# A change to a kernel

A Trainium2 kernel in raw Bass. Each change is traced through the code before it is run; then its result is given, and at the end why.

## The inputs

From the reference program:

~~~python
D_MODEL = 1024
BATCH = 1
SEQ = 256
DEPTH = 1
M_HEADS = 4
M_DQK = 128
M_DV = 128
M_CHUNK = 64
CONV_W = 4
F_HEADS = 8
F_DH = 64
Q_BLOCK = 128
N_EXPERTS = 32
TOP_K = 4
D_FF = D_MODEL
SWIGLU_ALPHA = 1.702
SWIGLU_LIMIT = 7.0
MOE_BLOCK = 256
DN_ALPHA = (2.0 * DEPTH) ** 0.25
DN_BETA = (8.0 * DEPTH) ** -0.25
LN_EPS = 1e-5
M_W = M_HEADS * M_DV
F_W = F_HEADS * F_DH
MQK_W = 2 * M_HEADS * M_DQK
MQK_OFF = 0
MV_OFF = MQK_OFF + MQK_W
MO_OFF = MV_OFF + M_W
MI_OFF = MO_OFF + M_W
MF_OFF = MI_OFF + M_HEADS
FQ_OFF = MF_OFF + M_HEADS
FK_OFF = FQ_OFF + F_W
FV_OFF = FK_OFF + F_W
FF_OFF = FV_OFF + F_W
GM_OFF = FF_OFF + F_HEADS
GF_OFF = GM_OFF + D_MODEL
IN_COLS = GF_OFF + D_MODEL
SPLIT_IDX = (MV_OFF, MO_OFF, MI_OFF, MF_OFF, FQ_OFF, FK_OFF, FV_OFF, FF_OFF, GM_OFF, GF_OFF)
kernel_name = "hybrid_mlstm_fox_moe_deepnorm"
_drawn_inputs = setup_inputs
def setup_inputs(seed: int = 0) -> dict:
    key = jax.random.key(seed)
    ks = jax.random.split(key, 20)
    L, D, E, F = DEPTH, D_MODEL, N_EXPERTS, D_FF
    def nrm(k, shape, scale):
        return jax.random.normal(k, shape, jnp.float32) * scale
    col_scale = np.ones((IN_COLS,), np.float32)
    col_scale[MV_OFF:MV_OFF + M_W] = DN_BETA
    col_scale[FV_OFF:FV_OFF + F_W] = DN_BETA
    b_off = np.zeros((IN_COLS,), np.float32)
    b_off[MF_OFF:MF_OFF + M_HEADS] = np.linspace(3.0, 6.0, M_HEADS)
    b_off[FF_OFF:FF_OFF + F_HEADS] = np.linspace(1.0, 5.0, F_HEADS)
    x = nrm(ks[0], (BATCH, SEQ, D), 1.0)
    w_in = nrm(ks[1], (L, D, IN_COLS), D ** -0.5) * jnp.asarray(col_scale)
    b_in = nrm(ks[2], (L, IN_COLS), 0.02) + jnp.asarray(b_off)
    m_conv_w = nrm(ks[3], (L, CONV_W, MQK_W), CONV_W ** -0.5)
    m_conv_b = nrm(ks[4], (L, MQK_W), 0.02)
    m_norm_g = 1.0 + nrm(ks[5], (L, M_W), 0.02)
    w_bm = nrm(ks[6], (L, M_W, D), DN_BETA * M_W ** -0.5)
    w_bf = nrm(ks[7], (L, F_W, D), DN_BETA * F_W ** -0.5)
    w_o = nrm(ks[8], (L, D, D), DN_BETA * D ** -0.5)
    ln1_g = 1.0 + nrm(ks[9], (L, D), 0.02)
    ln1_b = nrm(ks[10], (L, D), 0.02)
    w_router = nrm(ks[11], (L, D, E), D ** -0.5)
    b_router = nrm(ks[12], (L, E), 0.01)
    w_gu = nrm(ks[13], (L, E, D, 2 * F), DN_BETA * D ** -0.5)
    b_gu = nrm(ks[14], (L, E, 2 * F), 0.02)
    w_dn = nrm(ks[15], (L, E, F, D), DN_BETA * F ** -0.5)
    b_dn = nrm(ks[16], (L, E, D), 0.02)
    ln2_g = 1.0 + nrm(ks[17], (L, D), 0.02)
    ln2_b = nrm(ks[18], (L, D), 0.02)
    return {"x": x, "w_in": w_in, "b_in": b_in, "m_conv_w": m_conv_w, "m_conv_b": m_conv_b,
            "m_norm_g": m_norm_g, "w_bm": w_bm, "w_bf": w_bf, "w_o": w_o,
            "ln1_g": ln1_g, "ln1_b": ln1_b, "w_router": w_router, "b_router": b_router,
            "w_gu": w_gu, "b_gu": b_gu, "w_dn": w_dn, "b_dn": b_dn,
            "ln2_g": ln2_g, "ln2_b": ln2_b}
def setup_inputs(seed=0):
    import zlib
    import numpy as np
    out = dict(_drawn_inputs(seed))
    spreads = {}
    factors = {'m_conv_b': 8.0,
     'm_norm_g': 31.057,
     'b_router': 6.943,
     'b_gu': 8.0,
     'b_dn': 6.31,
     'ln2_g': 23.808,
     'ln2_b': 24.01,
     'w_bf': 3.361}
    for name, (base, spread) in spreads.items():
        noise = np.random.default_rng([zlib.crc32(name.encode()), seed]).standard_normal(out[name].shape)
        drawn = base * np.exp(spread * noise) if base else spread * noise
        out[name] = __import__('jax').numpy.asarray(drawn.astype(out[name].dtype))
    for name, factor in factors.items():
        out[name] = (out[name] * factor).astype(out[name].dtype)
    return out
~~~

## The kernel

This version passes the check below. Parts that the changes do not touch are left out, as marked.

~~~python
from contextlib import ExitStack
import concourse.bass as bass
from concourse import mybir
F32 = mybir.dt.float32
BF16 = mybir.dt.bfloat16
F32R = mybir.dt.float32r
I32 = mybir.dt.int32
U32 = mybir.dt.uint32
ALU = mybir.AluOpType
ACT = mybir.ActivationFunctionType
AX = mybir.AxisListType
P = 128
D = 1024
T = 256
TT = T // P
KC = D // P
M_HEADS, M_D = 4, 128
F_HEADS, F_D = 8, 64
CONV_W = 4
E = 32
TOP_K = 4
D_FF = 1024
SLOTS = 64
MAX_ITEMS = T * TOP_K // SLOTS + E - 1
ITEMS = MAX_ITEMS + 1
GATHER_FIRST = 7
ALPHA = 2.0 ** 0.25
LN_EPS = 1e-5
SW_ALPHA, SW_LIMIT = 1.702, 7.0
NEG = -1e30
MQK, MV, MO, MI, MF, FQ, FK, FV, FF, GM, GF = 0, 1024, 1536, 2048, 2052, 2056, 2568, 3080, 3592, 3600, 4624
GROUPS = [MQK, MQK + 512, MV, FQ, FK, FV, MO, GM, GM + 512, GF, GF + 512]
TOKEN_MAJOR = {2, 5}
W_B0, W_B1, W_O0, W_O1, WO_MID = 11, 12, 13, 14, 15
RAW_REGIONS = 3
REGIONS = 6
RWORDS = KC * 512
ARENA = 9372
SLOT_WORDS = 2 * D_FF
SLOTS_E = 12
HALF = SLOTS_E // 2
THIRD = HALF * SLOT_WORDS
GU_SLOTS = KC
SPLITS = 4
TAIL = ["Y0", "Y1", "Y2", "O0", "Y3", "O1", "Y4", "O2", "Y5", "O3", "Y6", "Y7", "O4", "O5", "O6", "O7"]
TAIL_AT = 4 * len(GROUPS)
N_SPLIT = TAIL_AT + len(TAIL)
BLOCK_UNIT, BLOCK_BANK = [], []
# ... lines 49 to 55 left out
def tail_unit(name):
    return TAIL_AT + TAIL.index(name)
def last_unit(n):
    return 4 * n + 3 if n < 11 else tail_unit({W_B0: "Y3", W_B1: "Y7", W_O0: "O3", W_O1: "O7"}[n])
UNITS = [(1, [2 * u, 2 * u + 1]) for u in range(4)] + [(0, [0, 1, 2, 3]), (0, [4, 5, 6, 7])]
STEPS = [
# ... lines 62 to 64 left out
V_STEPS = [
# ... lines 66 to 68 left out
PARAM_ROWS = dict(mqk=0, mo=8, fq=12, fk=16, gm=20, gf=28, cw=36, cb=68, ng=76)
N_PARAM = 80
def build(nc, x, w_in, b_in, m_conv_w, m_conv_b, m_norm_g, w_bm, w_bf, w_o, ln1_g, ln1_b,
          w_router, b_router, w_gu, b_gu, w_dn, b_dn, ln2_g, ln2_b, out):
    with ExitStack() as ctx:
        def sb(name, shape, dt=F32):
            return ctx.enter_context(nc.sbuf_tensor(name, shape, dt))
        def sem(name):
            return ctx.enter_context(nc.semaphore(name))
        bank = [ctx.enter_context(nc.psum_tensor(f"bank{b}", [P, 512], F32)) for b in range(8)]
        with ExitStack() as early:
            early.enter_context(nc.sbuf_tensor("below_split", [P, 2 * THIRD], F32))
            split = early.enter_context(nc.sbuf_tensor("split", [P, THIRD], F32R))
        with ExitStack() as early:
            early.enter_context(nc.sbuf_tensor("below_heads", [P, THIRD - 4096], F32))
            heads_split = early.enter_context(nc.sbuf_tensor("heads_split", [P, 4096], F32R))
        ring = sb("ring", [P, 3 * THIRD])
        first = ring[:, 0:THIRD]
        arena = sb("arena", [P, ARENA])
        place, at = [first], [0]
        def parts(words, n, t):
            w = n * t
            return [words[:, k * w:(k + 1) * w].rearrange("p (b t) -> p b t", t=t) for k in range(2)]
        x_hi, x_lo = parts(split[:, 0:2 * KC * T], KC, T)
        y_hi, y_lo = x_hi, x_lo
        w_split = [split[:, 2 * KC * T + 2 * KC * P * k:2 * KC * T + 2 * KC * P * (k + 1)] for k in range(SPLITS)]
        wo_mid = sb("wo_mid", [P, 2 * D])
        hm_hi, hm_lo = parts(heads_split[:, 0:2048], 4, T)
        hf_hi, hf_lo = parts(heads_split[:, 2048:4096], 4, T)
        def region(n):
            o = THIRD + (n % RAW_REGIONS) * RWORDS
            return ring[:, o:o + RWORDS]
        def raw_pieces(k):
# ... lines 102 to 113 left out
        def split_pieces(k, part):
            w = w_split[k % SPLITS][:, part * KC * P:(part + 1) * KC * P]
            if k < TAIL_AT and k // 4 in TOKEN_MAJOR:
                return [w.rearrange("p (c n) -> p c n", n=512)]
            if k < TAIL_AT or TAIL[k - TAIL_AT][0] == "Y":
                return [w.rearrange("p (c n) -> p c n", n=P)]
            return [w]
        def slot(half, k):
            o = half % 3 * THIRD + k % HALF * SLOT_WORDS
            return ring[:, o:o + SLOT_WORDS]
        h = sb("h", [P, TT, D])
# ... lines 125 to 137 left out
        def take(words):
            at[0] += words
            return place[0][:, at[0] - words:at[0]]
        pt_words = take(6 * 512)
        PT = pt_words.rearrange("p (u n) -> p u n", n=512)
# ... lines 143 to 159 left out
        hfT = fqT
        assert at[0] == 4 * SLOT_WORDS
        qk = take(2048).rearrange("p (b t) -> p b t", t=T)
        fkz = take(2048).rearrange("p (b t) -> p b t", t=T)
        assert at[0] == THIRD
        place[0], at[0] = arena, 0
        ln_g, ln_b = wo_mid[:, 0:D], wo_mid[:, D:2 * D]
        moe_at = at[0]
        gm = take(2048).rearrange("p (b t) -> p b t", t=T)
        gf = take(2048).rearrange("p (b t) -> p b t", t=T)
        mo = take(1024).rearrange("p (b t) -> p b t", t=T)
        hmT = mo
        hT = gf
        moe_end, route_at = at[0], at[0]
        vm = take(TT * M_HEADS * (M_D + 1)).rearrange("p (a h d) -> p a h d", a=TT, h=M_HEADS)
        fv = take(TT * 512).rearrange("p (a n) -> p a n", a=TT)
# ... lines 176 to 178 left out
        row_mid = take(T).bitcast(BF16)
        route_end = at[0]
        rowpack = take(T)
        upad = take(2 * (T + 4)).rearrange("p (b t) -> p b t", b=2)
# ... lines 183 to 185 left out
        rrec = small[:, 64:96]
        msum = small[:, 96:128]
        hstat = small[:, 128:128 + 16]
        hrstd = small[:, 144:152]
        rden = small[:, 152:160]
        bn6 = small[:, 160:160 + 24]
        lstat = small[:, 184:184 + 4]
        lrstd = small[:, 188:190]
        colT = take(TT * 64).rearrange("p (a r) -> p a r", a=TT)
        em = take(8).rearrange("p (a h) -> p a h", a=TT)
        assert at[0] <= ARENA, at[0]
        at[0] = moe_at
        xgT = take(512).rearrange("p (c s) -> p c s", s=SLOTS)
        glu, sig, lin, half_act, act = (take(512) for _ in range(5))
        actT = take(512).rearrange("p (c s) -> p c s", s=P)
        ydn = take(512)
        pick = take(TT * SLOTS).rearrange("p (a s) -> p a s", a=TT)
        gated = take(TT * P).rearrange("p (a s) -> p a s", a=TT)
        gatedT = take(TT * P).rearrange("p (a t) -> p a t", a=TT)
        selb_w = take(SLOTS // 2)
        assert at[0] <= moe_end
        selb = selb_w.bitcast(BF16)[0:96, :]
        at[0] = route_at
        lg = take(TT * E).rearrange("p (a e) -> p a e", a=TT)
        br = take(E)
        top8 = take(TT * 8).rearrange("p (a k) -> p a k", a=TT)
        idx8 = take(TT * 8).rearrange("p (a k) -> p a k", a=TT)
        idxf = take(TT * 8).rearrange("p (a k) -> p a k", a=TT)
        ntop = take(2)
        gsum = take(2)
        mask = take(TT * E).rearrange("p (a e) -> p a e", a=TT)
        gexp = take(TT * E).rearrange("p (a e) -> p a e", a=TT)
        gpg = take(TT * 64).rearrange("p (a r) -> p a r", a=TT)
        gpgT = take(T).rearrange("p (a t) -> p a t", a=TT)[0:64]
        iota_e = take(E)
        iota_slot = take(SLOTS)
        iota_item = take(ITEMS)
        item_off = take(ITEMS)
        cnt = take(1)
        nb = take(1)
        st_col = take(1)
        start_sb = take(E)
        ownT = take(ITEMS)
        own = take(ITEMS)
        local = take(TT * ITEMS).rearrange("p (a i) -> p a i", a=TT)
        igate = take(TT * ITEMS).rearrange("p (a i) -> p a i", a=TT)
        slot1 = take(TT * E).rearrange("p (a e) -> p a e", a=TT)
        assert at[0] <= route_end, (at[0], route_end)
        mask3 = sb("mask3", [P, TT, 3, E], BF16)
        nbb = sb("nbb", [96, 1], BF16)
        nbB = sb("nbB", [32, P], BF16)
        table = upad.rearrange("p b t -> p (b t)")[0:1, :].bitcast(I32)
        items_end = table[:, 0:E + 1]
        last_item = table[:, E + 1:2 * E + 1]
        x_in = sem("x_in"); wg_in = sem("wg_in"); par_in = sem("par_in"); gb_in = sem("gb_in")
        bias_in = sem("bias_in"); vb_in = sem("vb_in"); wr_in = sem("wr_in"); br_in = sem("br_in")
        ln1_in = sem("ln1_in"); ln2_in = sem("ln2_in")
        blk_in = [sem(f"blk_in{n}") for n in range(16)]
        half_in = [sem(f"half_in{b}") for b in range(2)]
        hi_sb = sem("hi_sb"); lo_sb = sem("lo_sb"); unit_used = sem("unit_used")
        slot_in = [sem(f"slot_in{k}") for k in range(SLOTS_E)]
        out_done = sem("out_done")
        consts = sem("consts"); pool_chain = sem("pool_chain"); wg_zero = sem("wg_zero")
# ... lines 249 to 256 left out
        x_hi_sb = sem("x_hi_sb"); x_lo_sb = sem("x_lo_sb"); xT_a = sem("xT_a"); hf_hi_sb = sem("hf_hi_sb")
        hf_lo_sb = sem("hf_lo_sb"); hm_hi_sb = sem("hm_hi_sb"); hm_lo_sb = sem("hm_lo_sb"); par_sb = sem("par_sb"); u_sb = sem("u_sb"); qk_sb = sem("qk_sb")
        proj_sb = sem("proj_sb"); logexp = sem("logexp"); z_sb = sem("z_sb"); rows_sb = sem("rows_sb")
        col_sb = sem("col_sb"); em_sb = sem("em_sb"); row3_sb = sem("row3_sb"); conv_sb = sem("conv_sb"); tap_sb = sem("tap_sb"); csig = sem("csig")
        max_sb = sem("max_sb"); exp_sb = sem("exp_sb"); prob_sb = sem("prob_sb"); PT_sb = sem("PT_sb")
        hf_sb = sem("hf_sb"); dec_sb = sem("dec_sb"); ptm_sb = sem("ptm_sb"); num_sb = sem("num_sb")
        hvar = sem("hvar"); heads_stat = sem("heads_stat"); hstd = sem("hstd"); hn_sb = sem("hn_sb"); gates_sig = sem("gates_sig"); hm_sb = sem("hm_sb")
        y_sb = sem("y_sb"); y_sum = sem("y_sum"); y_hi_sb = sem("y_hi_sb"); var1 = sem("var1"); std1 = sem("std1"); h1_sb = sem("h1_sb")
        hT_a = sem("hT_a"); lgmax = sem("lgmax"); gexp_sb = sem("gexp_sb")
        mask_sb = sem("mask_sb"); nb_sb = sem("nb_sb"); gpg_sb = sem("gpg_sb"); gpgT_sb = sem("gpgT_sb"); own_sb = sem("own_sb")
        tables = sem("tables")
        v_chain = sem("v_chain"); a_chain = sem("a_chain")
        pick_sb = sem("pick_sb"); gated_sb = sem("gated_sb"); selb_sb = sem("selb_sb")
        glu_sb = sem("glu_sb"); sig_sb = sem("sig_sb"); act_sb = sem("act_sb"); moe_v = sem("moe_v")
        xg_sb = sem("xg_sb"); actT_sb = sem("actT_sb"); gatedT_sb = sem("gatedT_sb"); ydn_sb = sem("ydn_sb")
        var2 = sem("var2"); std2 = sem("std2"); fin_sb = sem("fin_sb")
        def chunks(w):
            return w.rearrange("(c p) n -> p c n", p=P)
        def rows(v):
            return v.rearrange("(r p) -> r p", p=P)
        win = w_in[0]
        bin_ = b_in[0]
        block = ctx.enter_context(nc.Block())
        @block.sync
        def _(sp):
            for tt in range(TT):
                sp.dma_start(h[:, tt, :], x[0, tt * P:(tt + 1) * P, :]).then_inc(x_in, 16)
            def load_block(n):
                if n == WO_MID:
                    sp.dma_start(wo_mid[:, :].rearrange("p (c n) -> p c n", n=D), chunks(w_o[0][512:768, :])).then_inc(blk_in[n], 16)
                elif n == W_O1:
# ... lines 288 to 325 left out
            def load_when_split(n):
                sp.wait_ge(lo_sb, last_unit(n - RAW_REGIONS) + 1)
                load_block(n)
# ... lines 329 to 333 left out
            sp.dma_start(br, b_router[0:1, :].to_broadcast([P, E])).then_inc(br_in, 16)
            def load_slot(k, e, half):
                dst = slot(half, k)
                if k < GU_SLOTS:
                    src = w_gu[0, e, k * P:(k + 1) * P, :] if isinstance(e, int) else \
                        w_gu[0][bass.ds(e, 1), k * P:(k + 1) * P, :].rearrange("a p n -> p (a n)")
                    sp.dma_start(dst, src).then_inc(slot_in[k], 16)
                else:
                    f0 = (k - GU_SLOTS) * 2 * P
                    src = chunks(w_dn[0, e, f0:f0 + 2 * P, :]) if isinstance(e, int) else \
                        w_dn[0][bass.ds(e, 1), f0:f0 + 2 * P, :].rearrange("a (c p) n -> p (a c) n", p=P)
                    sp.dma_start(dst.rearrange("p (c n) -> p c n", n=D), src).then_inc(slot_in[k], 16)
# ... lines 346 to 371 left out
            sp.wait_ge(tables, 1)
            def load_half(e, loaded, first, half, e_last):
                last = sp.value_load(last_item[0:1, bass.ds(e_last, 1)], min_val=0, max_val=MAX_ITEMS - 1)
                for k in range(first, first + HALF):
                    sp.wait_ge(slot_in[k], loaded)
                for k in range(first, first + HALF):
                    sp.wait_ge(released, last * SLOTS_E + ((k + HALF) % SLOTS_E + 1))
                    load_slot(k, e, half)
# ... lines 380 to 394 left out
            def link(ins):
                count[0] += 1
                ins.then_inc(pool_chain, 1)
                pool.wait_ge(pool_chain, count[0])
# ... lines 399 to 455 left out
        def _(pe):
            def transposes(src, banks, done, idn=ident):
                for g in range(4):
                    for c in range(2):
                        for tt in range(TT):
                            last = pe.transpose(bank[banks[g]][:, (c * TT + tt) * P:(c * TT + tt + 1) * P],
                                                src[:, tt, (2 * g + c) * P:(2 * g + c + 1) * P], idn[:, :])
                    last.then_inc(done, 1)
            def keep_busy(n, b):
                for _ in range(n):
                    pe.matmul(bank[b][:, 0:P], identb[:, :], ones_b[:, :], start=True, stop=True)
# ... lines 467 to 469 left out
            def product(out, stationary, moving, start, stop):
                (s_hi, s_lo), (m_hi, m_lo) = stationary, moving
                pe.matmul(out, s_hi, m_hi, start=start, stop=False)
                pe.matmul(out, s_hi, m_lo, start=False, stop=False)
                return pe.matmul(out, s_lo, m_hi, start=False, stop=stop)
# ... lines 475 to 536 left out
            def turn(u):
                pe.wait_ge(prob_sb, u + 1)
                if u >= 2:
                    pe.wait_ge(PT_sb, u - 1)
                for j in range(4):
                    last = pe.transpose(bank[4 + u % 2][:, j * P:(j + 1) * P], pr[:, u % 2, j * P:(j + 1) * P], ident[:, :])
                last.then_inc(T_ps, 1)
# ... lines 544 to 557 left out
            def decay(hd):
# ... lines 559 to 568 left out
                pe.matmul(bank[3][:, 0:T], qk[:, 4 + hd, 0:P], qk[:, hd, :], start=True, stop=True)
                pe.matmul(bank[3][:, T:T + P], qk[:, 4 + hd, P:T], qk[:, hd, P:T], start=True, stop=True).then_inc(B_ps, 1)
            def numerators(hd):
                pe.wait_ge(ptm_sb, hd + 1)
                if hd < 2:
                    pe.wait_ge(PT_sb, 5 + hd)
                if hd >= 2:
                    pe.wait_ge(num_sb, hd - 1)
                o = bank[4 + hd % 2]
                w = ptm[:, hd % 2, :]
                pe.matmul(o[:, 0:M_D + 1], w[:, 0:P], vm[:, 0, hd, :], start=True, stop=True)
                pe.matmul(o[:, T:T + M_D + 1], w[:, P:T], vm[:, 0, hd, :], start=True, stop=False)
                pe.matmul(o[:, T:T + M_D + 1], w[:, T:T + P], vm[:, 1, hd, :], start=False, stop=True).then_inc(N_ps, 1)
            kinds = {"S": scores, "T": turn, "V": values, "B": decay, "N": numerators}
            for k, steps in enumerate(STEPS):
# ... lines 584 to 609 left out
            def mix(c, tt, j):
                w = [split_pieces(tail_unit(f"O{c}"), part)[0][:, j * 512:(j + 1) * 512] for part in range(2)]
                return product(bank[2 * tt + j][:, :], [y[:, c, tt * P:(tt + 1) * P] for y in (y_hi, y_lo)], w,
                               c == 0, c == KC - 1)
            def mix_both(c):
                if c == 0:
                    pe.wait_ge(proj_sb, 32)
                    pe.wait_ge(hm_sb, 2)
                pe.wait_ge(lo_sb, tail_unit(f"O{c}") + 1)
                pe.wait_ge(y_sb, c + 1)
                for tt in range(TT):
                    for j in range(2):
                        last = mix(c, tt, j)
                last.then_inc(unit_used, 1)
# ... lines 624 to 654 left out
            def open_sums(tt):
                for j in range(2):
                    pe.matmul(bank[4 + 2 * tt + j][:, :], aident[:, :], h[:, tt, j * 512:(j + 1) * 512],
                              start=True, stop=False, skip_group_check=True)
            open_sums(0)
            keep_busy(10, 2)
            for tt in range(TT):
                pe.wait_ge(mask_sb, tt + 1)
                pe.matmul(bank[3][0:96, 0:1], mask3[:, tt, :, :].rearrange("p g e -> p (g e)"), ones_b[:, 0:1],
                          start=(tt == 0), stop=(tt == TT - 1)).then_inc(cnt_ps, 1)
            pe.matmul(bank[2][:, 0:E], below[:, :], mask3[:, 0, 0, :], start=True, stop=True)
            pe.matmul(bank[2][:, E:2 * E], ones_b[:, :], mask3[:, 0, 0, :], start=True, stop=False)
            pe.matmul(bank[2][:, E:2 * E], below[:, :], mask3[:, 1, 0, :], start=False, stop=True).then_inc(cnt_ps, 1)
            open_sums(1)
            keep_busy(6, 0)
            pe.wait_ge(nb_sb, 1)
            pe.matmul(bank[1][0:96, 1:2], upto3[:, :, :].rearrange("p g e -> p (g e)"), nbb[0:32, :], start=True, stop=True)
            pe.matmul(bank[3][0:1, 0:E], nbb[0:32, :], upto3[:, 0, :], start=True, stop=True)
            pe.matmul(bank[0][:, 0:E], nbB[:, :], start64[:, :], start=True, stop=True).then_inc(end_ps, 1)
            keep_busy(6, 2)
            pe.wait_ge(gpg_sb, 1)
# ... lines 676 to 681 left out
            for tt in range(TT):
                pe.matmul(bank[1][:, tt * ITEMS:(tt + 1) * ITEMS], gpgT[0:32, tt, :], own[0:32, :], start=True, stop=True)
                last = pe.matmul(bank[2][:, tt * ITEMS:(tt + 1) * ITEMS], gpgT[32:64, tt, :], own[32:64, :],
                                 start=True, stop=True)
            last.then_inc(item_ps, 1)
            def gather(chunks=range(KC)):
                for c in chunks:
                    for tt in range(TT):
                        last = pe.matmul(bank[3][:, c * SLOTS:(c + 1) * SLOTS], h[:, tt, c * P:(c + 1) * P],
                                         pick[:, tt, :], start=(tt == 0), stop=(tt == TT - 1))
                if chunks[-1] == KC - 1:
                    last.then_inc(xg_ps, 1)
            def scatter(tile_done=None):
                for tt in range(TT):
                    for j in range(2):
                        last = pe.matmul(bank[4 + 2 * tt + j][:, :], gatedT[64 * j:64 * j + 64, tt, :],
                                         ydn[64 * j:64 * j + 64, :], start=False, stop=False, skip_group_check=True)
                    if tile_done is not None:
                        last.then_inc(tile_done, 1)
            pe.wait_ge(tables, 1)
            n = pe.value_load(items_end[0:1, E:E + 1], min_val=E, max_val=MAX_ITEMS)
            keep_busy(20, 3)
            pe.wait_ge(pick_sb, 1)
            gather()
            pe.wait_ge(xg_ps, 1)
            keep_busy(12, 0)
            def expert(e, third):
                begin, end = (pe.value_load(items_end[0:1, bass.ds(e + k, 1)], min_val=k, max_val=MAX_ITEMS) for k in range(2))
                with pe.Fori(begin, end) as i:
                    pe.wait_ge(xg_sb, i + 1)
                    pe.wait_ge(actT_sb, i + 1)
                    pe.wait_ge(gatedT_sb, i + 1)
                    for k in range(GU_SLOTS):
                        if k == GU_SLOTS // 2:
                            pe.wait_ge(ydn_sb, i + 1)
                            scatter()
                        pe.wait_ge(slot_in[k], e * 16 + 16)
                        for b in range(2):
                            for j in range(2):
                                o = D_FF * b + 512 * j
                                last = pe.matmul(bank[b][64 * j:64 * j + 64, :], xgT[:, k, :], slot(2 * third + k // HALF, k)[:, o:o + 512],
                                                 start=(k == 0), stop=(k == GU_SLOTS - 1))
                        last.then_inc(released, 1)
                        if k == GU_SLOTS - 2:
                            pe.wait_ge(selb_sb, i + 1)
                            for b in range(2):
                                for j in range(2):
                                    o = D_FF * b + 512 * j
                                    pe.matmul(bank[b][64 * j:64 * j + 64, :], selb, bias3[:, o:o + 512],
                                              start=False, stop=False)
                    pe.wait_ge(pick_sb, i + 2)
                    gather(range(GATHER_FIRST))
                    pe.wait_ge(act_sb, i + 1)
                    for q in range(4):
                        last = pe.transpose(bank[0][:, q * P:(q + 1) * P], act[:, q * P:(q + 1) * P], ident[:, :])
                    last.then_inc(tr_ps, 1)
                    gather(range(GATHER_FIRST, KC))
                    pe.wait_ge(gated_sb, i + 1)
                    for tt in range(TT):
                        last = pe.transpose(bank[1][:, tt * P:(tt + 1) * P], gated[:, tt, :], ident[:, :])
                    last.then_inc(gates_ps, 1)
                    for j in range(2):
                        o = 2 * D + 512 * j
                        pe.matmul(bank[2][64 * j:64 * j + 64, :], selb, bias3[:, o:o + 512], start=True, stop=False)
                    pe.wait_ge(actT_sb, i + 2)
                    for k in range(GU_SLOTS, SLOTS_E):
                        pe.wait_ge(slot_in[k], e * 16 + 16)
                        for c in range(2):
                            f = 2 * (k - GU_SLOTS) + c
                            for j in range(2):
                                last = pe.matmul(bank[2][64 * j:64 * j + 64, :],
                                                 actT[:, f % 4, 64 * (f // 4):64 * (f // 4) + 64],
                                                 slot(2 * third + k // HALF, k)[:, c * D + 512 * j:c * D + 512 * j + 512],
                                                 start=False, stop=(f == KC - 1))
                        last.then_inc(released, 1)
            with pe.Fori(0, E // 3) as t:
                for step in range(3):
                    expert(t * 3 + step, step)
            for e in range(E - E % 3, E):
                expert(e, e % 3)
            pe.wait_ge(ydn_sb, n + 1)
            scatter(final_ps)
        @block.scalar
        def _(sc):
            count = [0]
            def link(ins):
                count[0] += 1
                ins.then_inc(a_chain, 1)
                sc.wait_ge(a_chain, count[0])
            def split_high(k):
                n, pieces = raw_pieces(k)
                if n == 0:
                    sc.wait_ge(half_in[k // 2], 16)
                elif k == TAIL_AT or raw_pieces(k - 1)[0] != n:
                    sc.wait_ge(blk_in[n], 32 if n in (W_B0, W_B1) else 16)
                if k >= SPLITS:
                    sc.wait_ge(unit_used, k - SPLITS + 1)
                for src, dst in zip(pieces, split_pieces(k, 0)):
                    last = sc.copy(dst, src)
                last.then_inc(hi_sb, 1)
            for g in range(4):
                sc.wait_ge(xT_ps, g + 1)
                sc.copy(x_hi[:, 2 * g:2 * g + 2, :], bank[4 + g][:, :].rearrange("p (c t) -> p c t", t=T)).then_inc(x_hi_sb, 1)
                if g % 2:
                    split_high(g // 2)
            for g in range(4):
                sc.wait_ge(x_lo_sb, g + 1)
                sc.copy(hT[:, 2 * g:2 * g + 2, :], bank[4 + g][:, :].rearrange("p (c t) -> p c t", t=T)).then_inc(xT_a, 1)
            for k in range(2, SPLITS):
                split_high(k)
            def conv_sigmoid(b):
                sc.wait_ge(conv_sb, b + 1)
                if b >= 2:
                    sc.wait_ge(qk_sb, b - 1)
                sc.activation(sg_c[:, b % 2, :], cv[:, b % 2, :], ACT.Sigmoid).then_inc(csig, 1)
# ... lines 797 to 824 left out
            def softmax_exp(u):
                tt, heads = UNITS[u]
                n = (tt + 1) * P
                sc.wait_ge(max_sb, u + 1)
                if u >= 2:
                    sc.wait_ge(T_ps, u - 1)
                for j in range(len(heads)):
                    last = sc.activation(pr[:, u % 2, j * n:(j + 1) * n], bank[2 + u % 2][:, j * n:(j + 1) * n], ACT.Exp,
                                         bias=negmax[:, 4 * u + j:4 * u + j + 1],
                                         accum_out=rsum[:, 4 * u + j:4 * u + j + 1])
                last.then_inc(exp_sb, 1)
            def decay_exp(hd):
                sc.wait_ge(B_ps, hd + 1)
                if hd >= 2:
                    sc.wait_ge(ptm_sb, hd - 1)
                for s, (o, n) in enumerate(((0, T), (T, P))):
                    sc.activation(dec[:, hd % 2, o:o + n], bank[2][:, o:o + n], ACT.Exp,
                                  bias=colT[:, s, hd:hd + 1]).then_inc(dec_sb, 1)
            def open_gate(g, blocks):
                sc.wait_ge(proj_sb, blocks)
                sc.activation(g, g, ACT.Sigmoid).then_inc(gates_sig, 1)
            for k, steps in enumerate(STEPS):
# ... lines 847 to 854 left out
                if k == 17:
                    for b in range(2):
                        sc.wait_ge(hm_sb, b + 1)
                        sc.copy(hm_hi[:, 2 * b:2 * b + 2, :], hmT[:, 2 * b:2 * b + 2, :]).then_inc(hm_hi_sb, 1)
                split_high(24 + k + SPLITS)
                if k == 13:
                    sc.wait_ge(hf_sb, 4)
                    sc.copy(hf_hi, hfT).then_inc(hf_hi_sb, 1)
                    open_gate(mo, 16)
                if k == 14:
# ... lines 865 to 870 left out
            for t, name in enumerate(TAIL):
                if t + SPLITS < len(TAIL):
                    split_high(TAIL_AT + t + SPLITS)
                if name[0] == "Y":
                    f = int(name[1])
                    sc.wait_ge(y_sum, f + 1)
                    sc.copy(y_hi[:, f, :], gm[:, f, :]).then_inc(y_hi_sb, 1)
            def first_std(tt):
                sc.wait_ge(var1, tt + 1)
                sc.activation(lrstd[:, tt:tt + 1], lrstd[:, tt:tt + 1], ACT.Sqrt).then_inc(std1, 1)
            first_std(0)
            for tt in range(TT):
                for g in range(2):
                    sc.wait_ge(hT_ps, 2 * tt + g + 1)
                    sc.copy(hT[:, 4 * g:4 * g + 4, tt * P:(tt + 1) * P],
                            bank[4 + 2 * tt + g][:, :].rearrange("p (c t) -> p c t", t=P)).then_inc(hT_a, 1)
                if tt == 0:
                    first_std(1)
            for tt in range(TT):
                sc.wait_ge(lgmax, tt + 1)
                sc.activation(gexp[:, tt, :], lg[:, tt, :], ACT.Exp, bias=ntop[:, tt:tt + 1]).then_inc(gexp_sb, 1)
            sc.wait_ge(tables, 1)
            n = sc.value_load(items_end[0:1, E:E + 1], min_val=E, max_val=MAX_ITEMS)
            def take_tokens():
                sc.copy(xgT, bank[3][:, :].rearrange("p (c s) -> p c s", s=SLOTS)).then_inc(xg_sb, 1)
            sc.wait_ge(xg_ps, 1)
            take_tokens()
            with sc.Fori(0, n) as i:
                sc.wait_ge(glu_sb, i + 1)
                sc.activation(sig, glu, ACT.Sigmoid, scale=SW_ALPHA).then_inc(sig_sb, 1)
                sc.wait_ge(xg_ps, i + 2)
                take_tokens()
                sc.wait_ge(gates_ps, i + 1)
                sc.copy(gatedT, bank[1][:, 0:T].rearrange("p (a t) -> p a t", a=TT)).then_inc(gatedT_sb, 1)
                sc.wait_ge(released, i * SLOTS_E + SLOTS_E)
                sc.copy(ydn, bank[2][:, :]).then_inc(ydn_sb, 1)
            for tt in range(TT):
                sc.wait_ge(var2, tt + 1)
                sc.activation(lrstd[:, tt:tt + 1], lrstd[:, tt:tt + 1], ACT.Sqrt).then_inc(std2, 1)
        @block.vector
        def _(v):
            count = [0]
            def link(ins):
                count[0] += 1
                ins.then_inc(v_chain, 1)
                v.wait_ge(v_chain, count[0])
            def split_low(k):
                v.wait_ge(hi_sb, k + 1)
                for src, hi, lo in zip(raw_pieces(k)[1], split_pieces(k, 0), split_pieces(k, 1)):
                    last = v.tensor_tensor(lo, src, hi.bitcast(F32), ALU.subtract)
                last.then_inc(lo_sb, 1)
            for g in range(4):
                v.wait_ge(x_hi_sb, g + 1)
                v.tensor_tensor(x_lo[:, 2 * g:2 * g + 2, :], bank[4 + g][:, :].rearrange("p (c t) -> p c t", t=T),
                                x_hi[:, 2 * g:2 * g + 2, :].bitcast(F32), ALU.subtract).then_inc(x_lo_sb, 1)
                if g % 2:
                    split_low(g // 2)
# ... lines 928 to 933 left out
            def gate_inputs():
                v.wait_ge(gate_ps, 1)
                v.wait_ge(gb_in, 48)
                link(v.tensor_scalar(z, bank[2][0:64, 0:T], gbias[0:64, :], None, ALU.add))
                v.scalar_tensor_tensor(out=ln1p, in0=z, scalar=-1.0, in1=z, op0=ALU.mult, op1=ALU.min).then_inc(z_sb, 1)
                v.tensor_scalar(gate_in[0:4, :], bank[2][64:68, 0:T], gbias[64:68, :], None, ALU.add)
            def gate_rows(step):
                if step == 0:
                    v.wait_ge(logexp, 1)
                    link(v.scalar_tensor_tensor(out=logf, in0=z, scalar=0.0, in1=ln1p, op0=ALU.min, op1=ALU.subtract))
                    v.wait_ge(consts, 2)
                    link(v.tensor_tensor_scan(z, ones256, logf, 0.0, ALU.mult, ALU.add))
                else:
                    link(v.tensor_tensor(rowpack[0:4, :], gate_in[0:4, :], z[0:4, :], ALU.subtract))
                    link(v.tensor_tensor_scan(ln1p[0:4, :], rowpack[0:4, :], rowpack[0:4, :], 0.0, ALU.max, ALU.max))
                    v.tensor_scalar(rowM[0:4, :], ln1p[0:4, :], -1.0, None, ALU.mult)
                    v.scalar_tensor_tensor(out=rowpack[32:36, :], in0=z[0:4, :], scalar=-1.0, in1=ln1p[0:4, :],
                                           op0=ALU.mult, op1=ALU.subtract)
                    v.tensor_scalar(rowF[0:8, :], z[32:40, :], -1.0, None, ALU.mult).then_inc(rows_sb, 1)
            def row_parts(step):
                if step == 0:
                    v.wait_ge(rows_sb, 1)
                    link(v.tensor_copy(row3[0:8, :], rows_MF[0:8, :]))
                    link(v.tensor_tensor(rows_MF[0:8, :], rows_MF[0:8, :], row3[0:8, :], ALU.subtract))
                    link(v.tensor_copy(row_mid[0:8, :], rows_MF[0:8, :]))
                else:
                    v.tensor_copy(row3[32:40, :], row_mid[0:8, :])
                    link(v.tensor_tensor(rows_MF[0:8, :], rows_MF[0:8, :], row_mid[0:8, :], ALU.subtract))
                    v.tensor_copy(row3[64:72, :], rows_MF[0:8, :]).then_inc(row3_sb, 1)
            def conv(b):
                v.wait_ge(tap_sb, b + 1)
                cw = PARAM_ROWS["cw"]
                u, o = upad[:, b % 2, :], cv[:, b % 2, :]
                for j in range(1, CONV_W):
                    w = param[:, cw + 8 * j + b:cw + 8 * j + b + 1]
                    last = v.scalar_tensor_tensor(out=o, in0=u[:, j:j + T], scalar=w, in1=o, op0=ALU.mult, op1=ALU.add)
                    if j < CONV_W - 1:
                        link(last)
                last.then_inc(conv_sb, 1)
            def silu(b):
                v.wait_ge(csig, b + 1)
                v.scalar_tensor_tensor(out=qk[:, b, :], in0=cv[:, b % 2, :], scalar=1.0 if b < 4 else M_D ** -0.5,
                                       in1=sg_c[:, b % 2, :], op0=ALU.mult, op1=ALU.mult).then_inc(qk_sb, 1)
# ... lines 977 to 982 left out
            for k in range(8, 24):
# ... lines 984 to 993 left out
                elif 16 <= k < 20:
                    for j in range(2):
                        r = slice(64 * j, 64 * j + 64)
                        last = v.tensor_scalar(fkz[r, 2 * b + j, :], bank[b % 2][r, 0:T], param[r, 16 + b:17 + b], None, ALU.add)
                    last.then_inc(proj_sb, 1)
# ... lines 999 to 1011 left out
            def row_max(u):
                tt, heads = UNITS[u]
                k = len(heads)
                v.wait_ge(S_ps, u + 1)
                link(v.tensor_reduce(negmax[:, 4 * u:4 * u + k],
                                     bank[2 + u % 2][:, :].rearrange("p (k n) -> p k n", k=k), AX.X, ALU.max))
                v.tensor_scalar(negmax[:, 4 * u:4 * u + k], negmax[:, 4 * u:4 * u + k], -1.0, None, ALU.mult).then_inc(max_sb, 1)
            def normalise(u):
                tt, heads = UNITS[u]
                k = len(heads)
                v.wait_ge(exp_sb, u + 1)
                r = rrec[:, 4 * u:4 * u + k]
                link(v.reciprocal(r, rsum[:, 4 * u:4 * u + k]))
                pp = pr[:, u % 2, :].rearrange("p (k n) -> p k n", k=k)
                v.tensor_tensor(pp, pp, r.unsqueeze(2).to_broadcast([P, k, 512 // k]), ALU.mult).then_inc(prob_sb, 1)
            def take_turned(u):
                v.wait_ge(T_ps, u + 1)
                if u == 0:
                    v.wait_ge(bias3_done, 1)
                v.tensor_copy(PT[:, u, :], bank[4 + u % 2][:, :]).then_inc(PT_sb, 1)
            def take_values(pair):
                v.wait_ge(V_ps, pair + 1)
                v.tensor_copy(hfT[:, pair, :], bank[6 + pair % 2][:, 0:T]).then_inc(hf_sb, 1)
            def weigh(hd):
                v.wait_ge(dec_sb, 2 * hd + 2)
                if hd >= 2:
                    v.wait_ge(N_ps, hd - 1)
                v.tensor_tensor(ptm[:, hd % 2, :], bank[3][:, 0:384], dec[:, hd % 2, :], ALU.mult).then_inc(ptm_sb, 1)
# ... lines 1040 to 1063 left out
            for k, steps in enumerate(V_STEPS):
# ... lines 1065 to 1079 left out
                if k == 18:
                    for b in range(2):
                        v.wait_ge(hm_hi_sb, b + 1)
                        v.tensor_tensor(hm_lo[:, 2 * b:2 * b + 2, :], hmT[:, 2 * b:2 * b + 2, :],
                                        hm_hi[:, 2 * b:2 * b + 2, :].bitcast(F32), ALU.subtract).then_inc(hm_lo_sb, 1)
                v.wait_ge(unit_used, 24 + k + 1)
                v.tensor_scalar(dest[k], bank[k % 2][:, 0:T], param[:, pcol[k]:pcol[k] + 1], None, ALU.add).then_inc(proj_sb, 1)
# ... lines 1087 to 1089 left out
                if k == 13:
                    v.wait_ge(hstd, 1)
                    link(v.reciprocal(hrstd, hrstd))
                    for tt in range(TT):
                        for hd in range(M_HEADS):
                            j = tt * M_HEADS + hd
                            last = v.tensor_scalar(hml[:, tt, hd, :], hml[:, tt, hd, :], hstat[:, 2 * j:2 * j + 1],
                                                   hrstd[:, j:j + 1], ALU.subtract, ALU.mult)
                    last.then_inc(hn_sb, 1)
                if k == 15:
                    v.wait_ge(hf_hi_sb, 1)
                    v.tensor_tensor(hf_lo, hfT, hf_hi.bitcast(F32), ALU.subtract).then_inc(hf_lo_sb, 1)
            def merge(f):
                v.wait_ge(unit_used, tail_unit(f"Y{f}") + 1)
                v.wait_ge(gates_sig, 5 if f >= 4 else 4)
                v.tensor_tensor(gm[:, f, :], bank[4 + f % 2][:, 0:T], gm[:, f, :], ALU.mult)
                link(v.tensor_tensor(gf[:, f, :], bank[6 + f % 2][:, 0:T], gf[:, f, :], ALU.mult))
                v.tensor_tensor(gm[:, f, :], gm[:, f, :], gf[:, f, :], ALU.add).then_inc(y_sum, 1)
            def merge_low(f):
                v.wait_ge(y_hi_sb, f + 1)
                v.tensor_tensor(y_lo[:, f, :], gm[:, f, :], y_hi[:, f, :].bitcast(F32), ALU.subtract).then_inc(y_sb, 1)
            for t, name in enumerate(TAIL):
                if name[0] == "Y":
# ... lines 1113 to 1117 left out
            for tt in range(TT):
# ... lines 1119 to 1128 left out
                link(v.scalar_tensor_tensor(out=h[:, tt, :], in0=h[:, tt, :], scalar=lstat[:, 2 * tt:2 * tt + 1], in1=ln_g,
                                            op0=ALU.subtract, op1=ALU.mult))
                v.wait_ge(std1, tt + 1)
                link(v.reciprocal(lrstd[:, tt:tt + 1], lrstd[:, tt:tt + 1]))
                for j in range(2):
                    cols = slice(j * 512, (j + 1) * 512)
                    v.scalar_tensor_tensor(out=h[:, tt, cols], in0=h[:, tt, cols], scalar=lrstd[:, tt:tt + 1],
                                           in1=ln_b[:, cols], op0=ALU.mult, op1=ALU.add).then_inc(h1_sb, 1)
# ... lines 1137 to 1168 left out
            link(v.tensor_copy(cnt[0:96, :], bank[1][0:96, 1:2]))
            link(v.tensor_tensor(st_col[0:96, :], cnt[0:96, :], nb[0:96, :], ALU.subtract))
            link(v.tensor_scalar(ownT[0:96, :], iota_item[0:96, :], cnt[0:96, :], None, ALU.is_lt))
            v.scalar_tensor_tensor(out=own[0:96, :], in0=iota_item[0:96, :], scalar=st_col[0:96, :],
# ... lines 1173 to 1179 left out
            link(v.tensor_tensor(local, bank[1][:, 0:TT * ITEMS].rearrange("p (a i) -> p a i", a=TT),
                                 item_off.unsqueeze(1).to_broadcast([P, TT, ITEMS]), ALU.subtract))
            def pick_tokens(i):
                for tt in range(TT):
                    last = v.tensor_scalar(pick[:, tt, :], iota_slot, local[:, tt, bass.ds(i, 1)], None, ALU.is_equal)
                last.then_inc(pick_sb, 1)
            def gate_tokens(i):
                for tt in range(TT):
                    for j in range(2):
                        last = v.tensor_scalar(gated[:, tt, 64 * j:64 * j + 64], iota_slot, local[:, tt, bass.ds(i, 1)],
                                               igate[:, tt, bass.ds(i, 1)], ALU.is_equal, ALU.mult)
                last.then_inc(gated_sb, 1)
            def select_bias(i):
                v.tensor_scalar(selb, ones_b[0:96, 0:SLOTS], own[0:96, bass.ds(i, 1)], None, ALU.mult).then_inc(selb_sb, 1)
            v.wait_ge(own_sb, 1)
            v.wait_ge(tables, 1)
            n = v.value_load(items_end[0:1, E:E + 1], min_val=E, max_val=MAX_ITEMS)
            pick_tokens(0)
            link(v.tensor_copy(igate, bank[2][:, 0:TT * ITEMS].rearrange("p (a i) -> p a i", a=TT)))
            gate_tokens(0)
            select_bias(0)
            v.memset(ydn, 0.0).then_inc(ydn_sb, 1)
            v.memset(gatedT, 0.0).then_inc(gatedT_sb, 1)
            v.memset(actT, 0.0).then_inc(actT_sb, 1)
            with v.Fori(0, n) as i:
                v.wait_ge(xg_ps, i + 1)
                pick_tokens(i + 1)
                v.wait_ge(released, i * SLOTS_E + GU_SLOTS)
                v.tensor_scalar(glu, bank[0][:, :], SW_LIMIT, None, ALU.min).then_inc(glu_sb, 1)
                v.tensor_scalar(lin, bank[1][:, :], SW_LIMIT, -SW_LIMIT, ALU.min, ALU.max).then_inc(moe_v, 1)
                v.wait_ge(moe_v, i * 2 + 1)
                v.scalar_tensor_tensor(out=half_act, in0=lin, scalar=1.0, in1=glu, op0=ALU.add, op1=ALU.mult).then_inc(moe_v, 1)
                v.wait_ge(moe_v, i * 2 + 2)
                v.wait_ge(sig_sb, i + 1)
                v.tensor_tensor(act, half_act, sig, ALU.mult).then_inc(act_sb, 1)
                v.wait_ge(tr_ps, i + 1)
                v.tensor_copy(actT, bank[0][:, :].rearrange("p (c s) -> p c s", s=P)).then_inc(actT_sb, 1)
                v.wait_ge(gates_ps, i + 1)
                gate_tokens(i + 1)
                v.wait_ge(released, i * SLOTS_E + SLOTS_E)
                select_bias(i + 1)
            def second_statistics(tt):
                v.wait_ge(final_ps, tt + 1)
                for j in range(2):
                    last = v.bn_stats(bn6[:, 12 * tt + 6 * j:12 * tt + 6 * j + 6], bank[4 + 2 * tt + j][:, :])
                link(last)
                link(v.bn_aggr(lstat[:, 2 * tt:2 * tt + 2], bn6[:, 12 * tt:12 * tt + 12]))
                v.tensor_scalar(lrstd[:, tt:tt + 1], lstat[:, 2 * tt + 1:2 * tt + 2], LN_EPS, None, ALU.add).then_inc(var2, 1)
            def second_norm(tt):
                for j in range(2):
                    cols = slice(j * 512, (j + 1) * 512)
                    last = v.scalar_tensor_tensor(out=h[:, tt, cols], in0=bank[4 + 2 * tt + j][:, :],
                                                  scalar=lstat[:, 2 * tt:2 * tt + 1], in1=ln_g[:, cols],
                                                  op0=ALU.subtract, op1=ALU.mult)
                link(last)
                v.wait_ge(std2, tt + 1)
                link(v.reciprocal(lrstd[:, tt:tt + 1], lrstd[:, tt:tt + 1]))
                for j in range(2):
                    cols = slice(j * 512, (j + 1) * 512)
                    v.scalar_tensor_tensor(out=h[:, tt, cols], in0=h[:, tt, cols], scalar=lrstd[:, tt:tt + 1],
                                           in1=ln_b[:, cols], op0=ALU.mult, op1=ALU.add).then_inc(fin_sb, 1)
# ... lines 1241 to 1244 left out
NAMES = ["x", "w_in", "b_in", "m_conv_w", "m_conv_b", "m_norm_g", "w_bm", "w_bf", "w_o", "ln1_g", "ln1_b",
         "w_router", "b_router", "w_gu", "b_gu", "w_dn", "b_dn", "ln2_g", "ln2_b"]
def kernel(**inputs):
    import concourse.bacc as bacc
    import numpy as np
    from concourse.bass_utils import run_bass_kernel_spmd
    nc = bacc.Bacc("TRN2", target_bir_lowering=False, num_devices=1)
    arrays, args = {}, {}
    for name in NAMES:
        a = np.ascontiguousarray(inputs[name])
        arrays[f"in_{name}"] = a
        args[name] = nc.dram_tensor(f"in_{name}", a.shape, mybir.dt.from_np(a.dtype), kind="ExternalInput").ap()
    out = nc.dram_tensor("out_h", (1, T, D), F32, kind="ExternalOutput").ap()
# ... lines 1258 to 1261 left out
~~~

## The check

Each version is built for the chip and then run in the instruction-level simulator with its race detector on. The run must end, and the outputs must be finite and agree with the reference within bounds. A version can fail by a data race, a semaphore race, a deadlock, NaN or inf, wrong values, a read of memory that it has not written, or a refusal by the build. The simulator fills memory that was never written with NaN and refuses most reads of bytes that still belong to an earlier tile. The race detector takes semaphore waits and drains, with what follows from them, as order. Queue order serves between TensorE's matmuls and transposes, except in the row-tile case below; on another engine it does not order a compute instruction's write after an earlier compute instruction's read, whatever the distance. It also counts as data races, when nothing orders them, two engines on one PSUM bank and 32-partition quadrant, reads included; two matmuls from different row tiles of one tiling mode into one bank and quadrant; and two Pool instructions in which different Q7 cores both read or both write the same 16 partitions, the cores being counted from each operand's start partition. A wait on an engine's compute instruction covers its earlier compute instructions. Most reads of SBUF or PSUM bytes last written under another tensor's name are refused, padding included.

## Change 1, to the kernel above

~~~diff
--- before.py
+++ after.py
@@ -82,6 +82,9 @@
         with ExitStack() as early:
             early.enter_context(nc.sbuf_tensor("below_heads", [P, THIRD - 4096], F32))
             heads_split = early.enter_context(nc.sbuf_tensor("heads_split", [P, 4096], F32R))
+        with ExitStack() as early:
+            early.enter_context(nc.sbuf_tensor("below_arena", [P, 3 * THIRD], F32))
+            arena_split = early.enter_context(nc.sbuf_tensor("arena_split", [P, ARENA], F32R))
         ring = sb("ring", [P, 3 * THIRD])
         first = ring[:, 0:THIRD]
         arena = sb("arena", [P, ARENA])
@@ -198,10 +201,12 @@
         xgT = take(512).rearrange("p (c s) -> p c s", s=SLOTS)
         glu, sig, lin, half_act, act = (take(512) for _ in range(5))
         actT = take(512).rearrange("p (c s) -> p c s", s=P)
-        ydn = take(512)
+        ydn_hi = arena_split[:, at[0]:at[0] + 512]
+        ydn_words = take(512)
         pick = take(TT * SLOTS).rearrange("p (a s) -> p a s", a=TT)
         gated = take(TT * P).rearrange("p (a s) -> p a s", a=TT)
-        gatedT = take(TT * P).rearrange("p (a t) -> p a t", a=TT)
+        gatedT_hi = arena_split[:, at[0]:at[0] + TT * P].rearrange("p (a t) -> p a t", a=TT)
+        gatedT_words = take(TT * P)
         selb_w = take(SLOTS // 2)
         assert at[0] <= moe_end
         selb = selb_w.bitcast(BF16)[0:96, :]
@@ -230,6 +235,9 @@
         local = take(TT * ITEMS).rearrange("p (a i) -> p a i", a=TT)
         igate = take(TT * ITEMS).rearrange("p (a i) -> p a i", a=TT)
         slot1 = take(TT * E).rearrange("p (a e) -> p a e", a=TT)
+        ydn_lo = arena_split[:, at[0]:at[0] + 512]
+        gatedT_lo = arena_split[:, at[0] + 512:at[0] + 512 + TT * P].rearrange("p (a t) -> p a t", a=TT)
+        low_words = take(512 + TT * P)
         assert at[0] <= route_end, (at[0], route_end)
         mask3 = sb("mask3", [P, TT, 3, E], BF16)
         nbb = sb("nbb", [96, 1], BF16)
@@ -269,6 +277,7 @@
         pick_sb = sem("pick_sb"); gated_sb = sem("gated_sb"); selb_sb = sem("selb_sb")
         glu_sb = sem("glu_sb"); sig_sb = sem("sig_sb"); act_sb = sem("act_sb"); moe_v = sem("moe_v")
         xg_sb = sem("xg_sb"); actT_sb = sem("actT_sb"); gatedT_sb = sem("gatedT_sb"); ydn_sb = sem("ydn_sb")
+        gatedT_lo_sb = sem("gatedT_lo_sb"); ydn_lo_sb = sem("ydn_lo_sb")
         var2 = sem("var2"); std2 = sem("std2"); fin_sb = sem("fin_sb")
         def chunks(w):
             return w.rearrange("(c p) n -> p c n", p=P)
@@ -694,8 +703,10 @@
             def scatter(tile_done=None):
                 for tt in range(TT):
                     for j in range(2):
-                        last = pe.matmul(bank[4 + 2 * tt + j][:, :], gatedT[64 * j:64 * j + 64, tt, :],
-                                         ydn[64 * j:64 * j + 64, :], start=False, stop=False, skip_group_check=True)
+                        half = slice(64 * j, 64 * j + 64)
+                        for g, y in ((gatedT_hi, ydn_hi), (gatedT_hi, ydn_lo), (gatedT_lo, ydn_hi)):
+                            last = pe.matmul(bank[4 + 2 * tt + j][:, :], g[half, tt, :], y[half, :],
+                                             start=False, stop=False, skip_group_check=True)
                     if tile_done is not None:
                         last.then_inc(tile_done, 1)
             pe.wait_ge(tables, 1)
@@ -710,10 +721,10 @@
                 with pe.Fori(begin, end) as i:
                     pe.wait_ge(xg_sb, i + 1)
                     pe.wait_ge(actT_sb, i + 1)
-                    pe.wait_ge(gatedT_sb, i + 1)
+                    pe.wait_ge(gatedT_lo_sb, i + 1)
                     for k in range(GU_SLOTS):
                         if k == GU_SLOTS // 2:
-                            pe.wait_ge(ydn_sb, i + 1)
+                            pe.wait_ge(ydn_lo_sb, i + 1)
                             scatter()
                         pe.wait_ge(slot_in[k], e * 16 + 16)
                         for b in range(2):
@@ -759,7 +770,7 @@
                     expert(t * 3 + step, step)
             for e in range(E - E % 3, E):
                 expert(e, e % 3)
-            pe.wait_ge(ydn_sb, n + 1)
+            pe.wait_ge(ydn_lo_sb, n + 1)
             scatter(final_ps)
         @block.scalar
         def _(sc):
@@ -901,9 +912,9 @@
                 sc.wait_ge(xg_ps, i + 2)
                 take_tokens()
                 sc.wait_ge(gates_ps, i + 1)
-                sc.copy(gatedT, bank[1][:, 0:T].rearrange("p (a t) -> p a t", a=TT)).then_inc(gatedT_sb, 1)
+                sc.copy(gatedT_hi, bank[1][:, 0:T].rearrange("p (a t) -> p a t", a=TT)).then_inc(gatedT_sb, 1)
                 sc.wait_ge(released, i * SLOTS_E + SLOTS_E)
-                sc.copy(ydn, bank[2][:, :]).then_inc(ydn_sb, 1)
+                sc.copy(ydn_hi, bank[2][:, :]).then_inc(ydn_sb, 1)
             for tt in range(TT):
                 sc.wait_ge(var2, tt + 1)
                 sc.activation(lrstd[:, tt:tt + 1], lrstd[:, tt:tt + 1], ACT.Sqrt).then_inc(std2, 1)
@@ -1198,8 +1209,10 @@
             link(v.tensor_copy(igate, bank[2][:, 0:TT * ITEMS].rearrange("p (a i) -> p a i", a=TT)))
             gate_tokens(0)
             select_bias(0)
-            v.memset(ydn, 0.0).then_inc(ydn_sb, 1)
-            v.memset(gatedT, 0.0).then_inc(gatedT_sb, 1)
+            v.memset(ydn_words, 0.0).then_inc(ydn_sb, 1)
+            v.memset(low_words[:, 0:512], 0.0).then_inc(ydn_lo_sb, 1)
+            v.memset(gatedT_words, 0.0).then_inc(gatedT_sb, 1)
+            v.memset(low_words[:, 512:], 0.0).then_inc(gatedT_lo_sb, 1)
             v.memset(actT, 0.0).then_inc(actT_sb, 1)
             with v.Fori(0, n) as i:
                 v.wait_ge(xg_ps, i + 1)
@@ -1216,8 +1229,13 @@
                 v.tensor_copy(actT, bank[0][:, :].rearrange("p (c s) -> p c s", s=P)).then_inc(actT_sb, 1)
                 v.wait_ge(gates_ps, i + 1)
                 gate_tokens(i + 1)
+                v.wait_ge(gatedT_sb, i + 2)
+                v.tensor_tensor(gatedT_lo, bank[1][:, 0:T].rearrange("p (a t) -> p a t", a=TT), gatedT_hi.bitcast(F32),
+                                ALU.subtract).then_inc(gatedT_lo_sb, 1)
                 v.wait_ge(released, i * SLOTS_E + SLOTS_E)
                 select_bias(i + 1)
+                v.wait_ge(ydn_sb, i + 2)
+                v.tensor_tensor(ydn_lo, bank[2][:, :], ydn_hi.bitcast(F32), ALU.subtract).then_inc(ydn_lo_sb, 1)
             def second_statistics(tt):
                 v.wait_ge(final_ps, tt + 1)
                 for j in range(2):
~~~

### Trace

1. The diff, in order.
 - Early stack: `below_arena` [P, 3*THIRD] F32, then `arena_split` [P, ARENA] F32R, a second name for the bytes of `arena`.
 - MoE carve: `ydn` becomes `ydn_hi` (under `arena_split`) and `ydn_words` (under `arena`). `gatedT` becomes `gatedT_hi` and `gatedT_words` likewise.
 - Route carve: `ydn_lo`, `gatedT_lo` under `arena_split`, with `low_words` (768 words) under `arena`.
 - Semaphores `gatedT_lo_sb`, `ydn_lo_sb`.
 - PE: `scatter` makes three F32R matmuls per (tt, j) into banks 4 to 7. Three waits move to the `_lo_sb` semaphores.
 - Scalar: the two copies write `gatedT_hi` and `ydn_hi`.
 - Vector: four memsets through `ydn_words`, `low_words`, `gatedT_words`. Two subtractions in the loop read banks 1 and 2.

2. Do the two names cover the same bytes? THIRD = 6 * 2048 = 12288 words, so `ring` takes 36864 words or 147456 bytes, a multiple of 128. `below_arena` has the same size, and `split` is already laid under `ring` in this way. `arena_split` therefore starts where `arena` starts. In the MoE carve, `xgT` and the five 512-word buffers end at 3072 and `actT` ends at 3584. `ydn` is 3584 to 4096, `pick` ends at 4224, `gated` at 4480, and `gatedT` is 4480 to 4736. Each slice is taken from `at[0]` before its `take`, so the offsets agree.

3. Does `low_words` fit below `route_end`? MAX_ITEMS = 16 + 31 = 47 and ITEMS = 48. The takes before it are: lg 64, br 32, top8, idx8 and idxf 48, ntop and gsum 4, mask and gexp 128, gpg 128, gpgT 256, iota_e 32, iota_slot 64, iota_item and item_off 96, cnt, nb and st_col 3, start_sb 32, ownT and own 96, local and igate 192, slot1 64. These make 1239. With 768 more the sum is 2007. The printed part of the region alone is vm 1032 + fv 1024 + row_mid 256 = 2312. The assertion holds. The lasting allocation does not grow, because the early stack is released.

4. Whose old bytes does `low_words` cover? It starts at 5120 + 1239 = 6359 and ends at 7127, inside `fv` (6152 to 7176). The last readers of `fv` are attention matmuls. `take_values` waits for `V_ps` on the Vector engine long before the memsets, so the old reads are finished.

5. Are the new matmuls legal on the PE? Output is banks 4 to 7, [128, 512] fp32, one bank each. The stationary operand is 64 rows by 128 columns and the moving one is 64 rows by 512. Half j = 0 uses rows 0 to 63 with banks 4 and 6, half j = 1 uses rows 64 to 127 with banks 5 and 7. Different row tiles never share a bank. Accumulation stays at `start=False` after `open_sums`, so the sums add up. The three terms hi·hi, hi·lo and lo·hi are the same form as `product`.

6. First trip of the semaphores. The memsets take `ydn_sb`, `ydn_lo_sb`, `gatedT_sb`, `gatedT_lo_sb` to 1. PE item 0 waits `gatedT_lo_sb >= 1`, which covers the earlier `gatedT_sb` memset on the same engine. At k = 4 it waits `ydn_lo_sb >= 1`. The scalar copy of `gatedT_hi` follows `gates_ps >= 1`, which comes after those PE waits, so its increment to 2 is ordered after the memset's.

7. Are banks 1 and 2 read by two engines at once? Vector waits `gatedT_sb, i + 2` before it reads bank 1, and that value is reached by the scalar copy of item i. It waits `ydn_sb, i + 2` before bank 2, in the same way. PE of item i+1 writes bank 1 only after `gatedT_lo_sb, i + 2`, and bank 2 only after `ydn_lo_sb, i + 2` and `scatter()`. So both banks are handed over PE, scalar, vector, PE.

8. Is a low buffer overwritten while `scatter` still reads it? At item i, `gatedT_lo` is written after `gates_ps >= i + 1`, whose transposes come after the scatter in program order. The Trainium skill's TensorE page says matmuls start and complete in program order. `ydn_lo` follows `released` 12(i+1), also later. No overwrite is open.

9. Can the new waits close a cycle? In a middle item, i = 10, Vector stops at `gatedT_sb >= 12`. Scalar needs `sig_sb` order, `xg_ps >= 12` and `gates_ps >= 11`. PE needs `pick_sb >= 12`, given at the top of Vector's trip, `act_sb >= 11`, and `gated_sb >= 11`, given one trip earlier. `actT_sb >= 12` for the down projection was given before Vector's new wait. Then scalar copies ydn after `released` 132 and Vector is freed. After the last item `ydn_lo_sb` is n + 1, which the final PE wait takes. No cycle appears.

10. Which name last wrote the bytes of each new read? From item 0's trip on, `ydn_hi` and `gatedT_hi` are written by `sc.copy(ydn_hi, ...)` and `sc.copy(gatedT_hi, ...)`, and the low parts by `v.tensor_tensor(ydn_lo, ...)` and `v.tensor_tensor(gatedT_lo, ...)`. All of these are under `arena_split`, and the vector's `.bitcast(F32)` reads keep that tensor. Steady state is consistent.

11. What about the first scatter, before any of these? In item 0 the order on PE is `xg_sb`, `actT_sb`, `gatedT_lo_sb >= 1`, k = 0 to 3, then `ydn_lo_sb >= 1` and `scatter()`. The scalar copy of `gatedT_hi` waits for `gates_ps >= 1`, and that of `ydn_hi` for `released >= 12`. Both follow this scatter. So only the memsets have written these bytes: `v.memset(ydn_words, 0.0)`, `v.memset(gatedT_words, 0.0)` and the two on `low_words`. All four targets come from `take`, which slices `place[0]`, here `arena`. The first matmul then reads `gatedT_hi` and `ydn_hi`, slices of `arena_split`.

12. Does the check allow that? It refuses most reads of bytes last written under another tensor's name. `arena` and `arena_split` are separate tensors at one address. The printed split users do keep the rule: `x_hi`, `hm_hi` and `hf_hi` are written and read through `split` or `heads_split`, and `y_hi` shares the view of `x_hi`. No printed line writes the four new buffers under `arena_split` before item 0's scatter.

13. Is there an earlier failure? Everything up to item 0's k = 4 is unchanged except the memsets, which write their own `arena` slices. The two subtractions each have one PSUM input, one SBUF input and an SBUF output, which the Vector engine takes. F32R operands are already built in `product`. Whether the builder traces F32R producers across names is not shown.

14. Weighing. Ordering, banks, space and semaphore counts hold. The fault is certain on every schedule: the first `scatter` of item 0 reads zeros written through `arena` under the name `arena_split`. The run is expected to stop there, with a read of bytes that belong to another tensor. What remains uncertain is whether the check treats the memset bytes more leniently.

Verdict before the run: it reads memory that it has not written, or goes out of bounds (chance of passing: 8 in 100).

### Result

The version read memory that it had not written, or went out of bounds.

~~~text
RuntimeError: Attempt to read data for sbuf tensor arena_split (id: 11) accessed memory that's potentially conflicting with
  - arena (line 75, 
~~~

## Trying a fix

Step 11 found it and step 12 named the rule. The message's reader is `arena_split` (id: 11), the conflicting writer `arena`; the rest is cut. A repair must write all four zero buffers through F32R views. Vector copies from zeroed `actT` do that without relying on an F32R memset.

~~~diff
--- before.py
+++ after.py
@@ -1210,9 +1210,10 @@
             gate_tokens(0)
             select_bias(0)
-            v.memset(ydn_words, 0.0).then_inc(ydn_sb, 1)
-            v.memset(low_words[:, 0:512], 0.0).then_inc(ydn_lo_sb, 1)
-            v.memset(gatedT_words, 0.0).then_inc(gatedT_sb, 1)
-            v.memset(low_words[:, 512:], 0.0).then_inc(gatedT_lo_sb, 1)
             v.memset(actT, 0.0).then_inc(actT_sb, 1)
+            v.wait_ge(actT_sb, 1)
+            v.tensor_copy(ydn_hi, actT.rearrange("p c s -> p (c s)")).then_inc(ydn_sb, 1)
+            v.tensor_copy(ydn_lo, actT.rearrange("p c s -> p (c s)")).then_inc(ydn_lo_sb, 1)
+            v.tensor_copy(gatedT_hi, actT[:, 0:TT, :]).then_inc(gatedT_sb, 1)
+            v.tensor_copy(gatedT_lo, actT[:, 0:TT, :]).then_inc(gatedT_lo_sb, 1)
             with v.Fori(0, n) as i:
                 v.wait_ge(xg_ps, i + 1)
~~~

All words that the first `scatter` reads are now written under `arena_split`, and each semaphore still starts at 1. The wait on `actT_sb` orders the zeroing before the copies. The loop overwrites `actT` only after `tr_ps`, behind the PE's wait on `gatedT_lo_sb`, so the copies have finished reading. No space is added. The remaining risk is a later fault in the F32R sums or their values, which the stopped run could not show. Chance of passing: 85 in 100.

The patched version passed the check.

The pass confirms that the named writes satisfy the check; the patched version was not run on a chip. Only the check is quieted: the same zeros reach the same addresses as before. The change's three terms stay; the cost is one more Vector wait and `actT` zeroed first. "A repair must write all four zero buffers through F32R views" is too strong for the check's read rule taken alone: that rule concerns the tensor's name, and step 10 says that `.bitcast(F32)` keeps it.

## Why change 1 failed

The deciding rule is the check's own: most reads of bytes last written under another tensor's name are refused, and this matmul's read was. Before the change `ydn` and `gatedT` were written and read under `arena` alone. In the repair `v.wait_ge(actT_sb, 1)` is needed, since the Trainium skill's VectorE page says queue order alone does not make a same-engine read-after-write safe.

By the code only the checker objects: both names cover the same addresses, the semaphores order the memsets before the scatter, and 0.0 is all-zero bits either way (not run).

The trace in hindsight. The forecast before the run was right, and steps 11 and 12 decided it. Step 9 is false where it says "Scalar needs `sig_sb` order": scalar waits `glu_sb` at `i + 1`, 11 for i = 10, and itself increments `sig_sb`. Its finding of no cycle stands, since Vector raises `glu_sb` before its new waits. Step 13 is too broad where it says that everything up to item 0's k = 4 is unchanged except the memsets: PE's opening wait there moved from `gatedT_sb` to `gatedT_lo_sb`, and the wait before the scatter from `ydn_sb` to `ydn_lo_sb`. Steps 6 and 11 take both into account. The counts 1239, 2007 and 132 hold on recount. Step 4 rests partly on the left-out `values` lines for the readers of `fv`. The first result settles the doubt in step 14 about leniency towards memset bytes. The builder doubt in step 13 is settled too: the failing version reached a read of `arena_split`, and the patched version passed the whole check.

To carry over. When a buffer moves to a second tensor name over the same bytes, find for each read the last write of its bytes, which for the first read may be the zero fill before a loop, and see that it was made under the name that the reader uses.
